# A change to a kernel

A Trainium2 kernel in raw Bass. Each change is traced through the code before it is run; then its result is given, and at the end why.

## The inputs

From the reference program:

~~~python
D_MODEL = 2048
BATCH = 1
SEQ = 256
DEPTH = 1
GLA_W = 3 * D_MODEL // 8
MLSTM_W = 3 * D_MODEL // 8
SGU_W = D_MODEL - GLA_W - MLSTM_W
GLA_HEADS = 4
GLA_DV = GLA_W // GLA_HEADS
GLA_DK = GLA_DV // 2
GLA_GATE_RANK = 16
GLA_GATE_TAU = 16.0
MLSTM_HEADS = 4
MLSTM_DV = MLSTM_W // MLSTM_HEADS
MLSTM_DK = MLSTM_DV // 2
CONV_WIDTH = 4
SGU_GROUPS = 4
SGU_CH = SGU_W // SGU_GROUPS
SGU_BLOCK = 128
REC_CHUNK = 64
D_FF = -(-8 * D_MODEL // 768) * 256
EPS = 1e-6
kernel_name = "hymba_style_gla_mlstm_gmlp_hybrid"
_drawn_inputs = setup_inputs
def setup_inputs(seed: int = 0) -> dict:
    key = jax.random.key(seed)
    ks = jax.random.split(key, 20)
    L, D = DEPTH, D_MODEL
    nrm = lambda k, shape, scale: jax.random.normal(k, shape, jnp.float32) * scale
    p = sum(_proj_sizes())
    gk = GLA_HEADS * GLA_DK
    mk = MLSTM_HEADS * MLSTM_DK
    return {
        "x": nrm(ks[0], (BATCH, SEQ, D), 1.0),
        "norm_mix": 1.0 + nrm(ks[1], (L, D), 0.1),
        "w_in": nrm(ks[2], (L, D, p), D ** -0.5),
        "gla_a2": nrm(ks[3], (L, GLA_GATE_RANK, gk), GLA_GATE_RANK ** -0.5),
        "gla_ab": nrm(ks[4], (L, gk), 0.1),
        "gla_norm": 1.0 + nrm(ks[5], (L, GLA_W), 0.1),
        "ml_conv": nrm(ks[6], (L, CONV_WIDTH, 2 * mk), CONV_WIDTH ** -0.5),
        "ml_ib": nrm(ks[7], (L, MLSTM_HEADS), 0.1),
        "ml_fb": 3.0 + 3.0 * jax.random.uniform(ks[8], (L, MLSTM_HEADS), jnp.float32),
        "ml_norm": 1.0 + nrm(ks[9], (L, MLSTM_W), 0.1),
        "sgu_ln_g": 1.0 + nrm(ks[10], (L, SGU_W), 0.1),
        "sgu_ln_b": nrm(ks[11], (L, SGU_W), 0.1),
        "sgu_w": nrm(ks[12], (L, SGU_GROUPS, SGU_BLOCK, SGU_BLOCK), SGU_BLOCK ** -0.5),
        "sgu_b": 1.0 + nrm(ks[13], (L, SGU_GROUPS, SGU_BLOCK), 0.1),
        "w_out": nrm(ks[14], (L, D, D), D ** -0.5),
        "norm_ffn": 1.0 + nrm(ks[15], (L, D), 0.1),
        "w_gu": nrm(ks[16], (L, D, 2 * D_FF), D ** -0.5),
        "w_down": nrm(ks[17], (L, D_FF, D), D_FF ** -0.5),
        "norm_final": 1.0 + nrm(ks[18], (D,), 0.1),
    }
def setup_inputs(seed=0):
    import zlib
    import numpy as np
    out = dict(_drawn_inputs(seed))
    spreads = {}
    factors = {'gla_ab': 3.929, 'ml_ib': 64.0, 'sgu_ln_b': 2.737}
    for name, (base, spread) in spreads.items():
        noise = np.random.default_rng([zlib.crc32(name.encode()), seed]).standard_normal(out[name].shape)
        drawn = base * np.exp(spread * noise) if base else spread * noise
        out[name] = __import__('jax').numpy.asarray(drawn.astype(out[name].dtype))
    for name, factor in factors.items():
        out[name] = (out[name] * factor).astype(out[name].dtype)
    return out
~~~

## The kernel

This version passes the check below. Parts that the changes do not touch are left out, as marked.

~~~python
from contextlib import ExitStack
import concourse.bass as bass
from concourse import mybir
F32 = mybir.dt.float32
F32R = mybir.dt.float32r
I8 = mybir.dt.int8
ALU = mybir.AluOpType
ACT = mybir.ActivationFunctionType
AX_X = mybir.AxisListType.X
P = 128
D = 2048
T = 256
NB = T // P
# ... lines 14 to 20 left out
FF = 5632
EPS = 1e-6
KC = D // P
FC = FF // P
GW = 512
UC = 2
R = 4
# ... lines 28 to 32 left out
IN_GROUPS = [(GQ, GW, 0), (GW, GW, GW), (2048, 272, 2048), (1024, GW, 1024), (1536, GW, 1536),
# ... lines 34 to 36 left out
UPG = KC // UC
UPD = FC // UC
NG_IN, NG_OUT, NG_FF, NG_DN = len(IN_GROUPS), D // GW, FF // GW, D // GW
# ... lines 40 to 45 stand in the diff
CONV_AT = [79, 84, 88, 93]
# ... lines 47 to 61 stand in the diff
        between = odd[len(lead):len(lead) + SUMMED - 1]
        rest = sorted(set(range(UPD)) - set(range(0, 2 * SUMMED, 2)) - set(lead) - set(between))
        groups = [("pair", k) for k in lead]
# ... lines 65 to 71 left out
        for kind, k in groups:
# ... lines 73 to 77 left out
SLOT_OF = {}
for _kind, _half, _k, _q, _v in DOWN:
    SLOT_OF[_q] = _v
# ... lines 81 to 88 left out
def hybrid_layer(nc, x, norm_mix, w_in, gla_a2, gla_ab, gla_norm, ml_conv, ml_ib, ml_fb, ml_norm,
                 sgu_ln_g, sgu_ln_b, sgu_w, sgu_b, w_out, norm_ffn, w_gu, w_down, norm_final, out):
    ctx = ExitStack()
    with ctx:
        def sb(name, shape, dt=F32, where=None, align=32):
            return (where or ctx).enter_context(nc.sbuf_tensor(name, shape, dt, align_bytes=align))
        sems = {}
        def sem(name):
            if name not in sems:
                sems[name] = ctx.enter_context(nc.semaphore(name))
            return sems[name]
        ident = sb("ident", [P, P])
# ... lines 101 to 103 left out
        ss_h, ms_h, rs_h = stat[:, 6:14], stat[:, 14:16], stat[:, 16:18]
        half_rs_h, half_rs2_h = stat[:, 18:20], stat[:, 20:22]
# ... lines 106 to 120 left out
        raw = sb("raw", [P, R, UC * GW], align=1024)
        w_hi = sb("w_hi", [P, R, UC * GW], F32R)
        w_lo = sb("w_lo", [P, R, UC * GW], F32R)
        wide = ExitStack()
        hT_hi = sb("hT_hi", [P, KC, T], F32R, wide)
        hT_lo = sb("hT_lo", [P, KC, T], F32R, wide)
        wide.close()
# ... lines 128 to 134 stand in the diff
        tok = sb("tok", [P, NB, TOKW], where=early)
        qT = sb("qT", [DK, H, T], where=early)
        kT = sb("kT", [DK, H, T], where=early)
# ... lines 138 to 150 left out
        late = ExitStack()
        actT_hi = sb("actT_hi", [P, FC, T], F32R, late, align=1024)
        actT_lo = sb("actT_lo", [P, FC, T], F32R, late, align=1024)
        gate_s = sb("gate_s", [P, NB, GW], where=late)
        act_tok = sb("act_tok", [P, NB, GW], where=late)
        s_lo = sb("s_lo", [P, SUMMED, 2, P], F32R, late, align=512)
        late.close()
        plain = ExitStack()
        actT_hi32 = sb("actT_hi32", [P, FC, T], F32, plain, align=1024)
        actT_lo32 = sb("actT_lo32", [P, FC, T], F32, plain, align=1024)
        sb("plain_gap", [P, 2 * NB, GW], F32, plain)
        s_32 = sb("s_32", [P, SUMMED, 2, P], F32, plain, align=512)
        plain.close()
        xin = tok[:, :, :].rearrange("p b n -> p (b n)")[:, 0:NB * D].rearrange("p (b n) -> p b n", b=NB)
# ... lines 165 to 192 left out
        acc = ctx.enter_context(nc.psum_tensor("acc", [P, 4, GW], F32))
        mx = ctx.enter_context(nc.psum_tensor("mx", [P, 4, GW], F32))
        loaded = [sem(f"w_loaded{s}") for s in range(R)]
        hi_ready, lo_ready, unit_used = sem("w_hi_ready"), sem("w_lo_ready"), sem("unit_used")
        def weights(w, row0, c0, width):
            return w[row0:row0 + UC * P, bass.ds(c0, width)].rearrange("(k p) n -> p k n", p=P)
        block = ctx.enter_context(nc.Block())
        @block.sync
        def _(sp):
            def load(w, u, slot, row0, c0, width, first=False):
                if not first:
                    sp.wait_ge(lo_ready, u - R + 1)
# ... lines 205 to 229 stand in the diff
                if kind in ("pair", "seven"):
                    load_down(2 * half, k, q)
# ... lines 232 to 241 left out
        def _(pool):
# ... lines 243 to 300 left out
            pool.wait_ge(sem("mix_lo"), MIXED_B)
            for b in range(NB):
# ... lines 303 to 309 stand in the diff
                rsqrt_mean(rs_f[:, b:b + 1], ms_f[:, b:b + 1], tot_f[:, b:b + 1], D, EPS, sem("rs_f_ready"))
        @block.scalar
        def _(act):
            act.wait_ge(sem("ident_ready"), 1)
            act.activation(stat[:, 88:89], ident[:, 0:1], ACT.Copy).then_inc(sem("table_warm"), 1)
            def high(u, slot, width, uses, fresh=False):
                act.wait_ge(loaded[slot], uses)
                if not fresh:
                    act.wait_ge(unit_used, u - R + 1)
                act.activation(w_hi[:, slot, 0:UC * width], raw[:, slot, 0:UC * width], ACT.Copy)\
                   .then_inc(hi_ready, 1)
# ... lines 321 to 327 left out
            def evacuate(g):
                _c0, width, at = IN_GROUPS[g]
# ... lines 330 to 353 left out
                    act.wait_ge(sem("residual_added"), 2 * n + b + 1)
# ... lines 355 to 358 left out
            def out_high(n):
                act.wait_ge(sem("x1T_psum"), n + 1)
                for i in range(2):
                    transposed_high((n % 2) * 2 + i, 4 * n + 2 * i, hT_hi, lambda c: cols[:, KC + c:KC + c + 1],
                                    sem("h2T_hi_ready"))
            act.wait_ge(sem("cols_ready"), 1)
# ... lines 365 to 380 stand in the diff
                if u == 19:
                    act.wait_ge(sem("sguT_psum"), 1)
                    act.activation(sguT, mx[:, 3, :].rearrange("p (g s) -> p g s", g=H), ACT.Copy)\
# ... lines 384 to 459 left out
            def gate_tanh(used, gates_read=None):
                act.wait_ge(unit_used, used)
                if gates_read is not None:
                    act.wait_ge(sem("act_ready"), gates_read)
                for b in range(NB):
                    act.activation(gate_s[:, b, :], acc[:, b, :], ACT.Tanh, scale=half_rs_h[:, b:b + 1])\
                       .then_inc(sem("gate_tanh"), 1)
            def act_high(groups, c):
# ... lines 468 to 489 stand in the diff
                    act.activation(junk_f[:, 0:GW], x1[:, b, n * GW:(n + 1) * GW], ACT.Square,
                                   accum_out=ss_f[:, b * NG_DN + n:b * NG_DN + n + 1]).then_inc(sem("f_squared"), 1)
                    act.wait_ge(sem("f_squared"), 2 * n + b + 1)
            def down_high(v, q, c0=0):
                act.wait_ge(loaded[q % R], 16 * (q // R + 1))
                act.wait_ge(unit_used, v - R + 1)
                act.activation(w_hi[:, v % R, c0:UC * GW], raw[:, q % R, c0:UC * GW], ACT.Copy).then_inc(hi_ready, 1)
            def sum_high(v, src, made):
                act.wait_ge(sem("w_sums"), made)
# ... lines 499 to 505 stand in the diff
            sevens = 0
            for i, (kind, half, k, q, v) in enumerate(DOWN):
# ... lines 508 to 530 left out
        def _(dve):
            chain = [0]
            def step(ins):
                chain[0] += 1
                ins.then_inc(sem("dve_chain"), 1)
            def settle():
                dve.wait_ge(sem("dve_chain"), chain[0])
            def low(u, slot, width):
                dve.wait_ge(hi_ready, u + 1)
                dve.tensor_tensor(w_lo[:, slot, 0:UC * width], raw[:, slot, 0:UC * width],
                                  w_hi[:, slot, 0:UC * width].bitcast(F32), ALU.subtract).then_inc(lo_ready, 1)
# ... lines 542 to 549 left out
            dve.wait_ge(sem("colsT_psum"), 1)
            dve.tensor_copy(cols[:, 0:KC], acc[:, 2, 0:KC]).then_inc(sem("cols_ready"), 1)
# ... lines 552 to 560 stand in the diff
                for h in range(H):
                    step(dve.tensor_scalar(cum[:, h, :], mx[0:DK, 2 + h // 2, (h % 2) * T:(h % 2 + 1) * T],
                                           cols96[:, h:h + 1], None, ALU.add))
# ... lines 564 to 612 left out
            def out_add(n):
                dve.wait_ge(unit_used, OUT_DONE[n])
                dve.wait_ge(sem("x_again"), 16 * NB)
                for b in range(NB):
                    dst = x1[:, b, n * GW:(n + 1) * GW]
                    dve.tensor_tensor(dst, acc[:, 2 * (n % 2) + b, :], dst, ALU.add).then_inc(sem("residual_added"), 1)
            def out_low(n):
                for i in range(2):
# ... lines 621 to 627 stand in the diff
                    dve.wait_ge(sem("rowsT_psum"), 1)
                    dve.tensor_copy(cols[:, KC:2 * KC + H], mx[:, 0, 0:KC + H]).then_inc(sem("rowsT_read"), 1)
# ... lines 630 to 707 left out
                if u in CONV_AT:
# ... lines 709 to 713 left out
                    for tap in range(1, 4):
                        for c, dst in pair:
                            dve.wait_ge(sem("dve_chain"), chain[0] - 1 if tap < 3 or c % 2 == 0 else chain[0])
                            w = cols96[:, H + 8 * tap + c:H + 8 * tap + c + 1]
                            ins = dve.scalar_tensor_tensor(out=dst, in0=mraw[:, c, tap:tap + T], scalar=w, in1=dst,
# ... lines 719 to 740 left out
                for at, buf, col, name in ((AT_V, gl_v, 0, "v"), (AT_U, gl_u, MQ, "u")):
                    for b in range(NB):
# ... lines 743 to 748 left out
                        if u == at + 4 + b:
                            dve.wait_ge(sem(f"gelu_tanh_{name}"), b + 1)
                            ins = dve.scalar_tensor_tensor(out=src, in0=buf(b), scalar=1.0, in1=src,
# ... lines 752 to 829 left out
            def gated(tanhs):
                for b in range(NB):
# ... lines 832 to 842 stand in the diff
                       .then_inc(sem("act_ready"), 1)
            def act_low(groups, c, summed=False):
                dve.wait_ge(sem("act_hi"), groups)
                d = bass.ds(c, 4)
                dve.tensor_tensor(actT_lo[:, d, :].rearrange("p c t -> p (c t)"), mx[:, 0:2, :].rearrange("p k n -> p (k n)"),
                                  actT_hi[:, d, :].rearrange("p c t -> p (c t)").bitcast(F32), ALU.subtract)\
                   .then_inc(sem("act_lo_made" if summed else "act_lo"), 1)
            def act_sums(j, g):
                a11, a12_, a21_, a22_ = (mx[:, 0, c * P:(c + 1) * P] for c in (0, 2, 1, 3))
                s1, s3 = (s_32[:, g, i, :].rearrange("p g n -> p (g n)") for i in range(2))
                c = bass.ds(j * 4 - 4, 1)
                s2, s4 = (t[:, c, P:2 * P].rearrange("p c t -> p (c t)") for t in (actT_hi32, actT_lo32))
                dve.wait_ge(sem("act_lo_made"), j)
                dve.tensor_copy(s4, a21_).then_inc(sem("a21_kept"), 1)
                dve.wait_ge(sem("a21_kept"), j)
                dve.tensor_tensor(s1, a22_, s4, ALU.add).then_inc(sem("s1_made"), 1)
                dve.tensor_tensor(s3, a11, s4, ALU.subtract).then_inc(sem("s3_made"), 1)
                dve.wait_ge(sem("s1_made"), j)
                dve.scalar_tensor_tensor(out=s2, in0=a11, scalar=-1.0, in1=s1, op0=ALU.mult, op1=ALU.add).then_inc(sem("s2_made"), 1)
# ... lines 862 to 897 stand in the diff
                else:
                    dve.wait_ge(unit_used, used)
                dst = x1[:, b, n * GW:(n + 1) * GW]
                dve.tensor_tensor(dst, acc[:, 2 * (n % 2) + b, :], dst, ALU.add).then_inc(sem("residual_added"), 1)
# ... lines 902 to 917 left out
                    dve.wait_ge(sem("act_ready"), 2 * NG_FF)
# ... lines 919 to 924 left out
                dve.wait_ge(sem("actT_psum"), NG_FF)
# ... lines 926 to 930 left out
            def summand_low(batch):
                for i, (hi, lo, s) in enumerate(summands(*SPLIT[batch])):
                    dve.wait_ge(sem("s_hi_ready"), 3 * batch + i + 1)
                    dve.tensor_tensor(lo, s, hi.bitcast(F32), ALU.subtract).then_inc(sem("s_lo_ready"), 1)
            def folded_parts(half):
                x = [[x1[:, b, (2 * half + i) * GW:(2 * half + i + 1) * GW] for i in range(2)] for b in range(NB)]
                return x, gate_s[:, 0, :], gate_s[:, 1, :]
            def fold_banks(half, used):
# ... lines 939 to 944 stand in the diff
                step(dve.tensor_tensor(x[1][1], p5, x[1][1], ALU.add))
                settle()
                step(dve.tensor_tensor(t6, p1, t6, ALU.add))
                settle()
                dve.tensor_tensor(t7, p7, t6, ALU.add).then_inc(sem("folded"), 1)
            def fold_sums(half):
                x, t6, t7 = folded_parts(half)
# ... lines 952 to 957 left out
            for i, (kind, half, k, q, v) in enumerate(DOWN):
# ... lines 959 to 961 left out
                        weight_sums(q, 2 * sevens, earlier)
                    earlier = v
# ... lines 964 to 970 stand in the diff
                        for b in range(NB):
                            down_add(0, b, v - 2)
# ... lines 973 to 1007 left out
        def _(pe):
            def transpose(dst, src, n):
                return pe.transpose(dst, src, ident[0:n, 0:n])
            def unit_block(b, slot, width, hi, lo, c, bank, first, last):
                for i in range(UC):
                    o = acc[:, bank + b, 0:width]
                    tb = slice(b * P, (b + 1) * P)
# ... lines 1015 to 1019 left out
            def unit(u, slot, *rest):
                pe.wait_ge(lo_ready, u + 1)
                for b in range(NB):
                    ins = unit_block(b, slot, *rest)
                ins.then_inc(unit_used, 1)
# ... lines 1025 to 1036 left out
            def x_transposed(b):
                if b >= 4:
                    pe.wait_ge(sem("hT_lo_ready"), 2 * (b - 3))
                for t in range(NB):
                    if b % 2 == 0:
                        pe.wait_ge(sem(f"x_loaded{t}{b // 2}"), 16)
                    for i in range(2):
# ... lines 1044 to 1055 stand in the diff
                        for b in range(NB):
                            ins = transpose(mx[0:DK, 2 * s + h // 2, (h % 2) * T + b * P:(h % 2) * T + (b + 1) * P],
                                            tok[:, b, c0 + h * DK:c0 + (h + 1) * DK], P)
# ... lines 1059 to 1085 left out
            def x1_transposed(n):
                pe.wait_ge(sem("residual_added"), 2 * (n + 1))
                if n < 2:
                    pe.wait_ge(sem("mix_lo"), MIXED_B)
                else:
                    pe.wait_ge(sem("h2T_lo_ready"), 4 * (n - 1))
                for i in range(4):
                    for b in range(NB):
                        c = 4 * n + i
                        ins = transpose(mx[:, (n % 2) * 2 + i // 2, (i % 2) * T + b * P:(i % 2) * T + (b + 1) * P],
                                        x1[:, b, c * P:(c + 1) * P], P)
                ins.then_inc(sem("x1T_psum"), 1)
            for u in range(U_FF):
# ... lines 1099 to 1108 left out
                else:
# ... lines 1110 to 1112 left out
                    if not done:
                        if n < 2:
                            pe.wait_ge(sem("in_out"), 2 * (NG_IN - 1 + n))
                        else:
# ... lines 1117 to 1125 stand in the diff
                    transpose(mx[:, 0, 0:KC + H], rowsA, KC + H)
                    transpose(mx[0:DK, 1, 0:H + 32], rowsB, H + 32).then_inc(sem("rowsT_psum"), 1)
# ... lines 1128 to 1237 left out
            def act_transposed(ready, banks_read=None):
                pe.wait_ge(sem("act_ready"), ready)
                if banks_read is not None:
                    pe.wait_ge(sem("act_lo"), banks_read)
                for i in range(4):
                    for b in range(NB):
# ... lines 1244 to 1272 stand in the diff
                opened.add((half, bank))
                o = (acc if bank < 4 else mx)[:, bank % 4, :]
# ... lines 1275 to 1277 left out
            def down_unit(v, k, half, right, last):
                pe.wait_ge(lo_ready, v + 1)
# ... lines 1280 to 1285 left out
            def down_seven(v, k, half, last, first):
                g = k // 2
                s1, s3 = ((s_hi[:, g, i, :], s_lo[:, g, i, :]) for i in range(2))
                s2, s4 = ((s_hi[:, g, 2 + i, :], t[:, 4 * g, P:2 * P]) for i, t in enumerate((actT_hi, actT_lo)))
                a11, a12_, a22_ = ((actT_hi[:, c, tb], actT_lo[:, c, tb])
                                   for c, tb in ((2 * k, slice(0, P)), (2 * k + 1, slice(0, P)), (2 * k + 1, slice(P, 2 * P))))
                def w(slot, i):
                    return w_hi[:, slot % R, i * GW:(i + 1) * GW], w_lo[:, slot % R, i * GW:(i + 1) * GW]
                pe.wait_ge(lo_ready, v + 1)
                if first:
                    pe.wait_ge(sem("act_lo"), NG_FF)
# ... lines 1297 to 1301 left out
                    pe.wait_ge(sem("residual_added"), 2 * NG_OUT + 1)
# ... lines 1303 to 1305 left out
                    pe.wait_ge(sem("residual_added"), 2 * NG_OUT + 3)
# ... lines 1307 to 1313 left out
            pe.wait_ge(sem("act_lo"), NG_FF - 1)
            pe.wait_ge(sem("gate_used"), 2 * NG_FF)
# ... lines 1316 to 1321 left out
                        pe.wait_ge(sem("act_lo"), NG_FF)
# ... lines 1323 to 1325 left out
                        pe.wait_ge(sem("act_ready"), 2 * NG_FF)
                    if i == FIRST_RIGHT + 1:
                        pe.wait_ge(sem("residual_added"), 2 * NG_OUT + 4)
# ... lines 1329 to 1361 left out
~~~

## The check

Each version is built for the chip and then run in the instruction-level simulator with its race detector on. The run must end, and the outputs must be finite and agree with the reference within bounds. A version can fail by a data race, a semaphore race, a deadlock, NaN or inf, wrong values, a read of memory that it has not written, or a refusal by the build. The simulator fills memory that was never written with NaN and refuses most reads of bytes that still belong to an earlier tile.

## Change 1, to the kernel above

~~~diff
--- before.py
+++ after.py
@@ -40,6 +40,12 @@
 U_OUT = NG_IN * UPG
 U_FF = U_OUT + NG_OUT * UPG
 U_DN = U_FF + NG_FF * 2 * UPG
+FF_ORDER = [("gate", 2, 0, 0), ("gate", 3, 1, 1), ("seven", 0, 2, 2), ("gate", 4, 4, 6), ("gate", 5, 5, 7),
+            ("seven", 1, 6, 8), ("gate", 6, 8, 12), ("gate", 7, 9, 13)] + [("up", k, 8 + k, 12 + k) for k in range(2, UPG)]
+FF_SLOTS = 20
+FF_BASE = U_FF + 2 * UPG - FF_SLOTS
+FF_SLOT_OF = [-4, -3, -2, -1] + [v + d for kind, _k, _i, v in FF_ORDER for d in ((0, 1) if kind == "seven" else (0,))]
+V_DN = FF_BASE + FF_SLOTS * NG_FF
 MIX_A, MIX_C, MIX_B = [0, 1, 2], [6, 7], [3, 4, 5]
 LEVEL_AT, AT_O_A, AT_OT_A = 38, 70, 82
 AT_IF, AT_RAW, AT_AM, AT_MB = 66, 74, 78, 87
@@ -47,15 +53,15 @@
 AT_V, AT_U, AT_LN, AT_MIXED, AT_OT_C = 76, 87, (83, 85), 88, 93
 AT_TANH, AT_SC, AT_O_B, AT_OT_B, AT_MO = 95, 96, 99, 103, 100
 MIXED_A, MIXED_C, MIXED_B = 6, 10, 16
-WARM = 8
+WARM, WARM_X, WARM_W = 8, 4, 5
+X_AHEAD = {0: (0,), 2: (1,), 4: (2, 3)}
 LAST = 3
-START_UNITS = [0, 1, 4, 5]
 OUT_ORDER = [(n, k) for n in (0, 1) for k in MIX_A + MIX_C] + [(n, k) for n in (0, 1) for k in MIX_B] \
     + [(n, k) for n in (2, 3) for k in range(UPG)]
 OUT_DONE = [U_OUT + max(i for i, (m, _k) in enumerate(OUT_ORDER) if m == n) + 1 for n in range(NG_OUT)]
 SUMMED = 9
 def down_order():
-    out, q, v = [], U_DN, U_DN
+    out, q, v = [], U_DN, V_DN
     odd = [1, 3, 5, 7, 9, 11, 13, 15, 17, 19]
     for half in range(2):
         lead = odd[:2] if half == 0 else []
@@ -128,7 +134,13 @@
         s_hi = sb("s_hi", [P, 10, 4, P], F32R)
         nf_row = sb("nf_row", [P, D])
         junk_f = sb("junk_f", [P, 2 * GW])
-        x1 = sb("x1", [P, NB, D])
+        resid = ExitStack()
+        x1 = sb("x1", [P, NB, D], where=resid)
+        resid.close()
+        ff_sum = sb("ff_sum", [P, 2, UC, GW])
+        ff_hi = sb("ff_hi", [P, UC, 4, P], F32R)
+        ff_lo = sb("ff_lo", [P, UC, 4, P], F32R)
+        x1_kept = nc.dram_tensor("x1_kept", (T, D), F32, kind="Internal").ap()
         early = ExitStack()
         mixT_hi = sb("mixT_hi", [P, KC, T], F32R, early, align=1024)
         mixT_lo = sb("mixT_lo", [P, KC, T], F32R, early, align=1024)
@@ -205,25 +217,32 @@
                 sp.dma_start(raw[:, slot, 0:UC * width].rearrange("p (k n) -> p k n", k=UC),
                              weights(w, row0, c0, width)).then_inc(loaded[slot], 16)
             sp.dma_start(rowsN[:, :], norm_mix.rearrange("(c p) -> c p", p=P)).then_inc(sem("norm_loaded"), 16)
-            for q in range(4):
-                for b in range(NB):
-                    sp.dma_start(xin[:, b, q * GW:(q + 1) * GW],
-                                 x[b * P:(b + 1) * P, q * GW:(q + 1) * GW]).then_inc(sem(f"x_loaded{b}{q}"), 16)
-                c0, width, _at = IN_GROUPS[0]
-                load(w_in, q, q, q * UC * P, c0, width, first=True)
-            for u in range(R, U_OUT):
+            for u in range(U_OUT):
+                for q in X_AHEAD.get(u, ()):
+                    for b in range(NB):
+                        sp.dma_start(xin[:, b, q * GW:(q + 1) * GW],
+                                     x[b * P:(b + 1) * P, q * GW:(q + 1) * GW]).then_inc(sem(f"x_loaded{b}{q}"), 16)
                 c0, width, _at = IN_GROUPS[u // UPG]
-                load(w_in, u, u % R, (u % UPG) * UC * P, c0, width)
+                load(w_in, u, u % R, (u % UPG) * UC * P, c0, width, first=u < R)
             u = U_OUT
             for n, k in OUT_ORDER:
                 load(w_out, u, u % R, k * UC * P, n * GW, GW)
                 u += 1
-            with sp.Fori(0, NG_FF) as j:
-                for k in range(2 * UPG):
-                    load(w_gu, j * (2 * UPG) + (U_FF + k), k % R, (k % UPG) * UC * P,
-                         j * GW + (FF if k >= UPG else 0), GW)
+            for k in range(2 * UPG):
+                load(w_gu, U_FF + k, k % R, (k % UPG) * UC * P, FF if k >= UPG else 0, GW)
+            def load_ff(j, k, i, up):
+                sp.wait_ge(lo_ready, j * FF_SLOTS + (FF_BASE + FF_SLOT_OF[i] + 1))
+                sp.dma_start(raw[:, i % R, :].rearrange("p (k n) -> p k n", k=UC),
+                             weights(w_gu, k * UC * P, j * GW + (FF if up else 0), GW)).then_inc(loaded[i % R], 16)
+            for j in range(1, NG_FF):
+                for kind, k, i, _v in FF_ORDER:
+                    if kind == "seven":
+                        load_ff(j, k, i, False)
+                        load_ff(j, k, i + 1, True)
+                    else:
+                        load_ff(j, k, i, kind == "up")
             def load_down(n, k, q):
-                sp.wait_ge(lo_ready, SLOT_OF.get(q - R, q - R) + 1)
+                sp.wait_ge(lo_ready, SLOT_OF.get(q - R, V_DN + q - R - U_DN) + 1)
                 sp.dma_start(raw[:, q % R, :].rearrange("p (k n) -> p k n", k=UC),
                              weights(w_down, k * UC * P, n * GW, GW)).then_inc(loaded[q % R], 16)
             for kind, half, k, q, _v in DOWN:
@@ -303,7 +322,14 @@
                 pool.dma_start(x1[:, b, :], x[b * P:(b + 1) * P, :]).then_inc(sem("x_again"), 16)
             pool.wait_ge(sem("tot_h_ready"), 1)
             rsqrt_mean(rs_h, ms_h, tot_h, D, EPS, sem("rs_h_ready"))
-            pool.wait_ge(unit_used, U_DN)
+            pool.wait_ge(sem("residual_added"), 2 * NG_OUT)
+            for b in range(NB):
+                pool.dma_start(x1_kept[b * P:(b + 1) * P, :], x1[:, b, :]).then_inc(sem("x1_stored"), 16)
+            pool.wait_ge(unit_used, V_DN)
+            pool.wait_ge(sem("gate_used"), 2 * NG_FF)
+            pool.wait_ge(sem("x1_stored"), 16 * NB)
+            for b in range(NB):
+                pool.dma_start(x1[:, b, :], x1_kept[b * P:(b + 1) * P, :]).then_inc(sem("x1_back"), 16)
             pool.dma_start(nf_row[:, :], norm_final.partition_broadcast(P)).then_inc(sem("nf_loaded"), 16)
             for b in range(NB):
                 pool.wait_ge(sem("tot_f_ready"), b + 1)
@@ -365,16 +391,14 @@
             for b in range(KC // 2):
                 act.wait_ge(sem("xT_psum"), b + 1)
                 transposed_high(b % 4, 2 * b, hT_hi, lambda c: cols[:, c:c + 1], sem("hT_hi_ready"))
-                if b in START_UNITS:
-                    k = START_UNITS.index(b)
-                    high(k, k, GW, 16, fresh=True)
-            for u in range(R, U_FF):
+                high(b, b % R, GW, 16 * (b // R + 1), fresh=b < R)
+            for u in range(UPG, U_FF):
                 g = u // UPG
                 high(u, u % R, IN_GROUPS[g][1] if g < NG_IN else GW, 16 * (u // R + 1))
                 if u % UPG == 3 and 1 <= g <= NG_IN:
                     evacuate(g - 1)
-                if u in (5, 6):
-                    b = u - 5
+                if u in (8, 9):
+                    b = u - 8
                     act.activation(junk, xin[:, b, :], ACT.Square, accum_out=ss_x[:, b:b + 1])\
                        .then_inc(sem("x_squared"), 1)
                     act.wait_ge(sem("x_squared"), b + 1)
@@ -468,22 +492,46 @@
                 act.wait_ge(sem("actT_psum"), groups)
                 act.activation(actT_hi[:, bass.ds(c, 4), :].rearrange("p c t -> p (c t)"),
                                mx[:, 0:2, :].rearrange("p k n -> p (k n)"), ACT.Copy).then_inc(sem("act_hi"), 1)
-            def gate_up(j, peeled):
+            def first_gate_up():
                 for k in range(2 * UPG):
-                    high(j * (2 * UPG) + (U_FF + k), k % R, GW, j * (16 * 2 * UPG // R) + 16 * ((U_FF + k) // R + 1))
-                    if peeled and k == 3:
+                    high(U_FF + k, k % R, GW, 16 * ((U_FF + k) // R + 1))
+                    if k == 3:
                         out_squares(NG_OUT - 1)
-                    if peeled and k == 6:
+                    if k == 6:
                         out_high(NG_OUT - 1)
-                    if k == 9 and not peeled:
-                        act_high(j, j * 4 - 4)
                     if k == 11:
-                        if peeled:
-                            act.wait_ge(sem("rs_h2_ready"), 1)
-                        gate_tanh(j * (2 * UPG) + (U_FF + UPG), None if peeled else j * 2)
-            gate_up(0, True)
+                        act.wait_ge(sem("rs_h2_ready"), 1)
+                        gate_tanh(U_FF + UPG)
+                act.wait_ge(sem("ff_sums_made"), 4)
+                act.activation(ff_hi[:, :, :, :].rearrange("p k s n -> p (k s n)"),
+                               ff_sum[:, 1, :, :].rearrange("p k n -> p (k n)"), ACT.Copy).then_inc(sem("ff_hi_ready"), 1)
+            def ff_high(j, i, v, c0=0):
+                act.wait_ge(loaded[i % R], j * (16 * 2 * UPG // R) + 16 * ((U_FF + i) // R + 1))
+                act.wait_ge(unit_used, j * FF_SLOTS + (FF_BASE + v - R + 1))
+                act.activation(w_hi[:, v % R, c0:UC * GW], raw[:, i % R, c0:UC * GW], ACT.Copy).then_inc(hi_ready, 1)
+            def ff_sum_high(j, d, v, made):
+                act.wait_ge(sem("ff_w_sums"), j * 4 + (made - 4))
+                act.wait_ge(unit_used, j * FF_SLOTS + (FF_BASE + v - R + 1))
+                act.activation(w_hi[:, v % R, :], ff_sum[:, d, :, :].rearrange("p k n -> p (k n)"), ACT.Copy)\
+                   .then_inc(hi_ready, 1)
+            def gate_up(j):
+                for kind, k, i, v in FF_ORDER:
+                    if kind == "up" and k == 3:
+                        act.wait_ge(unit_used, j * FF_SLOTS + (FF_BASE + 12))
+                        act.activation(ff_sum[:, 0, 0, :], mx[:, 2, :], ACT.Copy).then_inc(sem("p1_kept"), 1)
+                    ff_high(j, i, v)
+                    if kind == "seven":
+                        ff_high(j, i + 1, v + 1, GW)
+                        ff_sum_high(j, 0, v + 2, 2 * k + 1)
+                        if k == 0:
+                            act_high(j, j * 4 - 4)
+                        ff_sum_high(j, 1, v + 3, 2 * k + 2)
+                    if kind == "up" and k == 5:
+                        act.wait_ge(sem("gate_folded"), j * 2)
+                        gate_tanh(j * FF_SLOTS + (FF_BASE + 14), j * 2)
+            first_gate_up()
             with act.Fori(1, NG_FF) as j:
-                gate_up(j, False)
+                gate_up(j)
             def down_squares(n):
                 for b in range(NB):
                     act.wait_ge(sem("residual_added"), 2 * NG_OUT + 2 * n + b + 1)
@@ -499,7 +547,7 @@
                 act.wait_ge(unit_used, v - R + 1)
                 act.activation(w_hi[:, v % R, :], src[:, :, :].rearrange("p k n -> p (k n)"), ACT.Copy).then_inc(hi_ready, 1)
             def summand_high(g0, g1):
-                act.wait_ge(unit_used, U_DN)
+                act.wait_ge(unit_used, V_DN)
                 act.wait_ge(sem("act_lo"), NG_FF - 1)
                 for hi, _lo, s in summands(g0, g1):
                     act.activation(hi, s, ACT.Copy).then_inc(sem("s_hi_ready"), 1)
@@ -552,9 +600,7 @@
             for b in range(KC // 2):
                 dve.wait_ge(sem("hT_hi_ready"), 2 * (b + 1))
                 transposed_low(b % 4, 2 * b, hT_hi, hT_lo, lambda c: cols[:, c:c + 1], sem("hT_lo_ready"))
-                if b in START_UNITS:
-                    k = START_UNITS.index(b)
-                    low(k, k, GW)
+                low(b, b % R, GW)
             def gla_logsig():
                 dve.wait_ge(sem("gla_pre_psum"), 1)
                 dve.wait_ge(sem("rowsT_read"), 2)
@@ -621,7 +667,7 @@
                     dve.wait_ge(sem("h2T_hi_ready"), 4 * n + 2 * i + 2)
                     transposed_low((n % 2) * 2 + i, 4 * n + 2 * i, hT_hi, hT_lo, lambda c: cols[:, KC + c:KC + c + 1],
                                    sem("h2T_lo_ready"))
-            for u in range(R, U_FF):
+            for u in range(UPG, U_FF):
                 g = u // UPG
                 low(u, u % R, IN_GROUPS[g][1] if g < NG_IN else GW)
                 if u == 13:
@@ -832,11 +878,26 @@
                     dve.wait_ge(sem("gate_tanh"), tanhs + b + 1)
                     dve.scalar_tensor_tensor(out=gate_s[:, b, :], in0=gate_s[:, b, :], scalar=1.0, in1=acc[:, b, :],
                                              op0=ALU.add, op1=ALU.mult).then_inc(sem("gate_used"), 1)
-            def activate(used, gates_done, transposed=None):
+            def up_part(b):
+                return junk_f[:, b * GW:(b + 1) * GW]
+            def activate_folded(groups, used):
+                for b in range(NB):
+                    if b == 0:
+                        dve.wait_ge(sem("up_block0"), groups)
+                        dve.wait_ge(sem("up_folded"), groups * 2)
+                    else:
+                        dve.wait_ge(unit_used, used)
+                    dve.tensor_tensor(up_part(b), acc[:, 2 + b, :], up_part(b), ALU.add).then_inc(sem("up_whole"), 1)
+                    if b == 0:
+                        dve.wait_ge(sem("gate_used"), groups * 2 + 2)
+                        dve.wait_ge(sem("actT_psum"), groups)
+                    dve.wait_ge(sem("up_whole"), groups * 2 + (b - 1))
+                    dve.scalar_tensor_tensor(out=act_tok[:, b, :], in0=up_part(b), scalar=half_rs2_h[:, b:b + 1],
+                                             in1=gate_s[:, b, :], op0=ALU.mult, op1=ALU.mult)\
+                       .then_inc(sem("act_ready"), 1)
+            def activate(used, gates_done):
                 dve.wait_ge(unit_used, used)
                 dve.wait_ge(sem("gate_used"), gates_done)
-                if transposed is not None:
-                    dve.wait_ge(sem("actT_psum"), transposed)
                 for b in range(NB):
                     dve.scalar_tensor_tensor(out=act_tok[:, b, :], in0=acc[:, 2 + b, :], scalar=half_rs2_h[:, b:b + 1],
                                              in1=gate_s[:, b, :], op0=ALU.mult, op1=ALU.mult)\
@@ -862,36 +923,121 @@
                 dve.wait_ge(sem("s2_made"), j)
                 dve.wait_ge(sem("s3_made"), j)
                 dve.tensor_tensor(s4, a12_, s2, ALU.subtract).then_inc(sem("act_lo"), 1)
-            def gate_up(j, peeled, after_first=False, summed=True):
+            def ff_summands():
+                dve.wait_ge(sem("x1_stored"), 16 * NB)
+                dve.wait_ge(sem("x1T_psum"), NG_OUT)
+                dve.wait_ge(sem("h2T_lo_ready"), KC)
+                full = ff_sum[:, 0, :, :].rearrange("p k n -> p (k n)")
+                tiles = full.rearrange("p (k c b n) -> p k c b n", k=UC, c=2, b=NB)
+                a11, a21_, a12_, a22_ = (tiles[:, :, c, b, :] for c in range(2) for b in range(NB))
+                s1, s3, s2, s4 = (ff_sum[:, 1, :, :].rearrange("p k (s n) -> p k s n", s=4)[:, :, i, :] for i in range(4))
+                step(dve.tensor_tensor(full, hT_hi[:, 0:4, :].rearrange("p c t -> p (c t)").bitcast(F32),
+                                       hT_lo[:, 0:4, :].rearrange("p c t -> p (c t)").bitcast(F32), ALU.add))
+                settle()
+                dve.tensor_tensor(s1, a21_, a22_, ALU.add).then_inc(sem("ff_sums_made"), 1)
+                dve.tensor_tensor(s3, a11, a21_, ALU.subtract).then_inc(sem("ff_sums_made"), 1)
+                dve.wait_ge(sem("ff_sums_made"), 1)
+                dve.tensor_tensor(s2, s1, a11, ALU.subtract).then_inc(sem("ff_sums_made"), 1)
+                dve.wait_ge(sem("ff_sums_made"), 3)
+                dve.tensor_tensor(s4, a12_, s2, ALU.subtract).then_inc(sem("ff_sums_made"), 1)
+            def ff_summands_low():
+                dve.wait_ge(sem("ff_hi_ready"), 1)
+                flat = ff_hi[:, :, :, :].rearrange("p k s n -> p (k s n)").bitcast(F32)
+                dve.tensor_tensor(ff_lo[:, :, :, :].rearrange("p k s n -> p (k s n)"),
+                                  ff_sum[:, 1, :, :].rearrange("p k n -> p (k n)"), flat, ALU.subtract)\
+                   .then_inc(sem("ff_lo_ready"), 1)
+            def first_gate_up():
                 for k in range(2 * UPG):
-                    low(j * (2 * UPG) + (U_FF + k), k % R, GW)
-                    if peeled and k == 3:
+                    low(U_FF + k, k % R, GW)
+                    if k == 3:
                         out_add(NG_OUT - 1)
-                    if peeled and k == 6:
+                    if k == 6:
                         out_low(NG_OUT - 1)
                         dve.wait_ge(sem("h_squared"), 2 * NG_OUT)
                         dve.tensor_reduce(out=tot_h, in_=ss_h.rearrange("p (b n) -> p b n", b=NB), axis=AX_X,
                                           op=ALU.add).then_inc(sem("tot_h_ready"), 1)
-                    if k == 3 and not peeled:
-                        activate(j * (2 * UPG) + U_FF, j * 2, None if after_first else j - 1)
-                    if k == 9 and not peeled:
-                        act_low(j, j * 4 - 4, summed)
-                        if summed:
-                            act_sums(j, bass.ds(j - 1, 1))
                     if k == 11:
-                        if peeled:
-                            dve.wait_ge(sem("rs_h_ready"), 1)
-                            step(dve.tensor_tensor(half_rs2_h, rs_h, rs_h, ALU.mult))
-                            dve.tensor_scalar(half_rs_h, rs_h, 0.5, None, ALU.mult).then_inc(sem("rs_h2_ready"), 1)
-                            settle()
-                            step(dve.tensor_scalar(half_rs2_h, half_rs2_h, 0.5, None, ALU.mult))
-                            settle()
-                        gated(j * 2)
-            gate_up(0, True)
-            gate_up(1, False, True)
+                        dve.wait_ge(sem("rs_h_ready"), 1)
+                        step(dve.tensor_tensor(half_rs2_h, rs_h, rs_h, ALU.mult))
+                        dve.tensor_scalar(half_rs_h, rs_h, 0.5, None, ALU.mult).then_inc(sem("rs_h2_ready"), 1)
+                        settle()
+                        step(dve.tensor_scalar(half_rs2_h, half_rs2_h, 0.5, None, ALU.mult))
+                        settle()
+                        gated(0)
+                    if k == 13:
+                        ff_summands()
+                ff_summands_low()
+            def ff_low(j, i, v, c0=0):
+                dve.wait_ge(hi_ready, j * FF_SLOTS + (FF_BASE + v + 1))
+                dve.tensor_tensor(w_lo[:, v % R, c0:UC * GW], raw[:, i % R, c0:UC * GW],
+                                  w_hi[:, v % R, c0:UC * GW].bitcast(F32), ALU.subtract).then_inc(lo_ready, 1)
+            def ff_sum_low(j, d, v):
+                dve.wait_ge(hi_ready, j * FF_SLOTS + (FF_BASE + v + 1))
+                dve.tensor_tensor(w_lo[:, v % R, :], ff_sum[:, d, :, :].rearrange("p k n -> p (k n)"),
+                                  w_hi[:, v % R, :].bitcast(F32), ALU.subtract).then_inc(lo_ready, 1)
+            def ff_weight_sums(j, i, k, opening=False):
+                a = i % R
+                for slot in range(2):
+                    dve.wait_ge(loaded[a + slot], j * (16 * 2 * UPG // R) + 16 * ((U_FF + i) // R + 1))
+                if k == 1:
+                    dve.wait_ge(lo_ready, j * FF_SLOTS + (FF_BASE + 6))
+                elif opening:
+                    dve.wait_ge(sem("ff_lo_ready"), 1)
+                else:
+                    dve.wait_ge(sem("gate_folded"), j * 2 - 2)
+                dve.tensor_tensor(ff_sum[:, 0, :, :], raw[:, a + 1, :].rearrange("p (k n) -> p k n", k=UC),
+                                  raw[:, a:a + 2, 0:GW], ALU.subtract).then_inc(sem("ff_w_sums"), 1)
+                dve.wait_ge(sem("ff_w_sums"), j * 4 + (2 * k - 3))
+                dve.tensor_tensor(ff_sum[:, 1, 0, :], raw[:, a + 1, GW:2 * GW], ff_sum[:, 0, 0, :], ALU.subtract)\
+                   .then_inc(sem("ff_t2"), 1)
+                dve.wait_ge(sem("ff_t2"), j * 2 + (k - 1))
+                dve.tensor_tensor(ff_sum[:, 1, 1, :], raw[:, a, GW:2 * GW], ff_sum[:, 1, 0, :], ALU.subtract)\
+                   .then_inc(sem("ff_w_sums"), 1)
+            p1, t6, t7 = (ff_sum[:, i // 2, i % 2, :] for i in range(3))
+            def fold_up(j):
+                dve.wait_ge(unit_used, j * FF_SLOTS + (FF_BASE + 12))
+                dve.wait_ge(sem("p1_kept"), j)
+                dve.tensor_tensor(t6, mx[:, 3, :], p1, ALU.add).then_inc(sem("t6_made"), 1)
+                dve.wait_ge(sem("t6_made"), j)
+                dve.tensor_tensor(t7, mx[:, 1, :], t6, ALU.add).then_inc(sem("t7_made"), 1)
+                dve.wait_ge(sem("act_ready"), j * 2)
+                dve.tensor_tensor(up_part(0), mx[:, 0, :], t6, ALU.add).then_inc(sem("up_folded"), 1)
+                dve.wait_ge(sem("t7_made"), j)
+                dve.tensor_tensor(up_part(1), mx[:, 0, :], t7, ALU.add).then_inc(sem("up_folded"), 1)
+            def fold_gate(j):
+                dve.wait_ge(unit_used, j * FF_SLOTS + (FF_BASE + 14))
+                dve.tensor_tensor(acc[:, 0, :], acc[:, 0, :], p1, ALU.add).then_inc(sem("gate_folded"), 1)
+                dve.tensor_tensor(acc[:, 1, :], acc[:, 1, :], t7, ALU.add).then_inc(sem("gate_folded"), 1)
+            def gate_up(j, opening=False, summed=True):
+                for kind, k, i, v in FF_ORDER:
+                    if kind == "seven":
+                        ff_weight_sums(j, i, k, opening)
+                    ff_low(j, i, v)
+                    if kind == "seven":
+                        if k == 0:
+                            if opening:
+                                activate(FF_SLOTS + FF_BASE, 2)
+                            else:
+                                activate_folded(j - 1, j * FF_SLOTS + FF_BASE)
+                        ff_low(j, i + 1, v + 1, GW)
+                        ff_sum_low(j, 0, v + 2)
+                        if k == 0:
+                            act_low(j, j * 4 - 4, summed)
+                            if summed:
+                                act_sums(j, bass.ds(j - 1, 1))
+                        ff_sum_low(j, 1, v + 3)
+                    if kind == "up":
+                        if k == 2:
+                            fold_up(j)
+                        if k == 5:
+                            fold_gate(j)
+                        if k == 6:
+                            gated(j * 2)
+            first_gate_up()
+            gate_up(1, True)
             with dve.Fori(2, SUMMED + 1) as j:
-                gate_up(j, False)
-            gate_up(SUMMED + 1, False, summed=False)
+                gate_up(j)
+            gate_up(SUMMED + 1, summed=False)
             def down_add(n, b, used):
                 if n == NG_DN - 1 and b == 0:
                     dve.wait_ge(sem("last_block0"), 1)
@@ -939,6 +1085,7 @@
                 p1, p5, p6, p7 = (mx[:, i, :] for i in range(4))
                 x, t6, t7 = folded_parts(half)
                 dve.wait_ge(unit_used, used)
+                dve.wait_ge(sem("x1_back"), 16 * NB)
                 step(dve.tensor_copy(t6, p6))
                 step(dve.tensor_tensor(x[0][0], p1, x[0][0], ALU.add))
                 step(dve.tensor_tensor(x[0][1], p5, x[0][1], ALU.add))
@@ -964,7 +1111,7 @@
                 down_low(v, q)
                 if kind == "pair":
                     if i == 1:
-                        activate(U_DN, 2 * NG_FF, NG_FF - 1)
+                        activate_folded(NG_FF - 1, V_DN)
                     down_low(v + 1, q + 1)
                 if kind == "seven":
                     if i == FIRST_RIGHT:
@@ -1044,12 +1191,16 @@
                         c = 2 * b + i
                         ins = transpose(mx[:, b % 4, i * T + t * P:i * T + (t + 1) * P], xin[:, t, c * P:(c + 1) * P], P)
                 ins.then_inc(sem("xT_psum"), 1)
-            for _ in range(WARM):
-                pe.matmul(acc[:, 3, 0:P], ident[:, :], ident[:, :], start=True, stop=True)
+            def keep_warm(n):
+                for _ in range(n):
+                    pe.matmul(acc[:, 3, 0:P], ident[:, :], ident[:, :], start=True, stop=True)
+            keep_warm(WARM)
             pe.wait_ge(sem("norm_loaded"), 16)
             transpose(acc[:, 2, 0:KC], rowsN, KC).then_inc(sem("colsT_psum"), 1)
-            for b in range(4):
-                x_transposed(b)
+            keep_warm(WARM_X)
+            x_transposed(0)
+            x_transposed(1)
+            keep_warm(WARM_W)
             def heads_transposed(q0, k0, done):
                 for s, c0 in enumerate((q0, k0)):
                     for h in range(H):
@@ -1117,9 +1268,8 @@
                             pe.wait_ge(sem("residual_added"), 2 * (n - 1))
                     pe.wait_ge(sem("mix_lo"), MIXED_A if k in MIX_A else MIXED_C if k in MIX_C else MIXED_B)
                     unit(u, u % R, GW, mixT_hi, mixT_lo, UC * k, 2 * (n % 2), not done, len(done) == UPG - 1)
-                if u < 2:
-                    x_transposed(4 + 2 * u)
-                    x_transposed(5 + 2 * u)
+                if u < UPG - 2:
+                    x_transposed(u + 2)
                 if u == 9:
                     pe.wait_ge(sem("rows_loaded"), 16 * 4)
                     pe.wait_ge(sem("hT_lo_ready"), KC)
@@ -1244,29 +1394,68 @@
                         ins = transpose(mx[:, i // 2, (i % 2) * T + b * P:(i % 2) * T + (b + 1) * P],
                                         act_tok[:, b, i * P:(i + 1) * P], P)
                 ins.then_inc(sem("actT_psum"), 1)
-            def gate_up(j, peeled, after_first=False):
+            def first_gate_up():
                 for k in range(2 * UPG):
-                    if k == 0 and not peeled:
+                    if k == 0:
+                        pe.wait_ge(sem("residual_added"), 2 * (NG_OUT - 1))
+                    if k == UPG:
+                        pe.wait_ge(sem("residual_added"), 2 * NG_OUT)
+                    if k < UPG:
+                        pe.wait_ge(sem("h2T_lo_ready"), UC * (k + 1))
+                    unit(U_FF + k, k % R, GW, hT_hi, hT_lo, UC * (k % UPG), 2 * (k // UPG), k % UPG == 0, k % UPG == UPG - 1)
+                    if k == 2:
+                        x1_transposed(NG_OUT - 1)
+            def ff_product(o, a, w, first, last):
+                pe.matmul(o, a[0], w[0], start=first, stop=False)
+                pe.matmul(o, a[0], w[1], start=False, stop=False)
+                return pe.matmul(o, a[1], w[0], start=False, stop=last)
+            def ff_seven(j, k, v):
+                def w(d, i):
+                    return tuple(t[:, (v + d) % R, i * GW:(i + 1) * GW] for t in (w_hi, w_lo))
+                s1, s3, s2, s4 = ((ff_hi[:, k, i, :], ff_lo[:, k, i, :]) for i in range(4))
+                a11, a12_, a22_ = ((hT_hi[:, c, tb], hT_lo[:, c, tb])
+                                   for c, tb in ((2 * k, slice(0, P)), (2 * k + 1, slice(0, P)), (2 * k + 1, slice(P, 2 * P))))
+                first, last = k == 0, k == 1
+                pe.wait_ge(lo_ready, j * FF_SLOTS + (FF_BASE + v + 1))
+                ff_product(mx[:, 2, :], a11, w(0, 0), first, last)
+                ff_product(acc[:, 0, :], a12_, w(0, 1), False, False).then_inc(unit_used, 1)
+                pe.wait_ge(lo_ready, j * FF_SLOTS + (FF_BASE + v + 2))
+                ff_product(acc[:, 2, :], s4, w(1, 1), first, False).then_inc(unit_used, 1)
+                pe.wait_ge(lo_ready, j * FF_SLOTS + (FF_BASE + v + 3))
+                if k == 0:
+                    pe.wait_ge(sem("act_lo"), j)
+                ff_product(mx[:, 0, :], s1, w(2, 0), first, last)
+                ff_product(mx[:, 1, :], s3, w(2, 1), first, last).then_inc(unit_used, 1)
+                pe.wait_ge(lo_ready, j * FF_SLOTS + (FF_BASE + v + 4))
+                ff_product(mx[:, 3, :], s2, w(3, 0), first, last)
+                ff_product(acc[:, 1, :], a22_, w(3, 1), False, False).then_inc(unit_used, 1)
+            def ff_unit(j, k, v, up):
+                pe.wait_ge(lo_ready, j * FF_SLOTS + (FF_BASE + v + 1))
+                for b in range(NB):
+                    for c in range(UC):
+                        a = [t[:, UC * k + c, b * P:(b + 1) * P] for t in (hT_hi, hT_lo)]
+                        w = [t[:, v % R, c * GW:(c + 1) * GW] for t in (w_hi, w_lo)]
+                        ins = ff_product(acc[:, 2 * up + b, :], a, w, (not up or b == 1) and k == 2 and c == 0,
+                                         k == UPG - 1 and c == UC - 1)
+                    if up and k == UPG - 1 and b == 0:
+                        ins.then_inc(sem("up_block0"), 1)
+                ins.then_inc(unit_used, 1)
+            def gate_up(j, opening=False):
+                for kind, k, _i, v in FF_ORDER:
+                    if v == 0:
                         pe.wait_ge(sem("gate_used"), j * 2)
-                    if k == UPG and not peeled:
-                        pe.wait_ge(sem("act_ready"), j * 2)
-                    if peeled:
-                        if k == 0:
-                            pe.wait_ge(sem("residual_added"), 2 * (NG_OUT - 1))
-                        if k == UPG:
-                            pe.wait_ge(sem("residual_added"), 2 * NG_OUT)
-                        if k < UPG:
-                            pe.wait_ge(sem("h2T_lo_ready"), UC * (k + 1))
-                    unit(j * (2 * UPG) + (U_FF + k), k % R, GW, hT_hi, hT_lo, UC * (k % UPG), 2 * (k // UPG),
-                         k % UPG == 0, k % UPG == UPG - 1)
-                    if peeled and k == 2:
-                        x1_transposed(NG_OUT - 1)
-                    if k == 5 and not peeled:
-                        act_transposed(j * 2, None if after_first else j - 1)
-            gate_up(0, True)
-            gate_up(1, False, True)
+                    if kind == "seven":
+                        if opening and k == 0:
+                            pe.wait_ge(sem("ff_lo_ready"), 1)
+                        ff_seven(j, k, v)
+                    else:
+                        ff_unit(j, k, v, kind == "up")
+                    if v == 0:
+                        act_transposed(j * 2, None if opening else j - 1)
+            first_gate_up()
+            gate_up(1, True)
             with pe.Fori(2, NG_FF) as j:
-                gate_up(j, False)
+                gate_up(j)
             opened = set()
             def product(bank, a, w, half, last):
                 first = (half, bank) not in opened
~~~

### Trace

1. Hunks in order.
 - Constants: FF_ORDER, FF_SLOTS=20, FF_BASE, FF_SLOT_OF, V_DN, X_AHEAD and the WARM counts; `down_order` starts v at V_DN.
 - SBUF: `x1` goes into a closed stack; `ff_sum`, `ff_hi`, `ff_lo` follow it; DRAM `x1_kept`.
 - sync: x and w_in loads interleaved; w_gu loads unrolled; new default in `load_down`.
 - pool: x1 stored (`x1_stored`) and fetched back (`x1_back`).
 - act: one `high` per start block, squares at u 8 and 9, new `gate_up`, `p1_kept`.
 - dve: `activate_folded`, `ff_summands`, `ff_weight_sums`, `fold_up`, `fold_gate`; `x1_back` wait in `fold_banks`.
 - pe: start order; `ff_seven`, `ff_unit`; banks acc 0-3 and mx 0-3.

2. Slot counts. A group has v = 0,1 | 2-5 | 6,7 | 8-11 | 12,13 | 14-19, which is 20. FF_BASE = U_FF-4, so j=1 starts at U_FF+16, right after the sixteen first-group units. V_DN = U_FF-4+220 = U_FF+16+200. All bases are multiples of 4, so `v % R` and `i % R` keep phase. A seven increments `unit_used` four times, `hi_ready` four times (two `ff_high`, two `ff_sum_high`) and `lo_ready` four times.

3. Raw slots. Load i waits for FF_SLOT_OF[i], the v of load i-4: i=0 gives -4 (the previous group's v=16, or unit U_FF+12 for j=1), i=6 gives 2, i=7 gives 3, i=10 gives 8, i=15 gives 13. Could load 6 overwrite raw[2] before the weight sums read it? The last sum that reads raw[2] is issued before `ff_low(j, i, v)`, whose increment is awaited. The Trainium skill's VectorE page describes each op waiting for the pipe to drain, and its warning concerns read-after-write rather than this read-then-overwrite. Moreover slot v=2's `ff_low` follows a sum that waited on `ff_t2`. Loaded counts grow 64 per group per slot, matching four loads. Down loads: q=U_DN gives V_DN-4+1, the final group's v=16. Closed.

4. The algebra. With B11,B21 gate rows and B12,B22 up rows, `ff_sum[0]` is T1=B12-B11 and T3=B22-B12; `ff_sum[1]` is T2=B22-T1 and B21-T2. PE: mx2=A11·B11, acc0 gets A12·B21, acc2 gets S4·B22, mx0=S1·T1, mx1=S3·T3, mx3=S2·T2, acc1 gets A22·(B21-T2). `fold_up` makes t6=P1+P6, t7=t6+P7, up0=P5+t6, up1=P5+t7; `fold_gate` adds P1 and t7. This is Winograd's form with P4's sign taken into the weights. The tile split gives A11, A21, A12, A22 in the generator's order, and ff_hi stores s1,s3,s2,s4 as `ff_seven` unpacks them.

5. Accumulation starts. Gate k=2 opens acc0 and acc1 at v=0. acc2 is opened by seven 0 at v=3, and `(not up or b == 1)` keeps up unit k=2 from reopening it. acc3 opens at v=14. mx banks open in seven 0 and close in seven 1. No group has its bits cleared midway.

6. x1 overlay. x1 is 2·2048·4 = 16384 bytes; ff_sum 8192 + ff_hi 4096 + ff_lo 4096 = 16384. Later addresses do not move. Is x1 dead before `full` is written? `x1_stored` 32 covers both stores, `x1T_psum` the transposes, and the k==6 `h_squared` wait the squares. Pool stores only after `residual_added` 8. Pool passes `tot_h_ready` (dve k==6) before dve reaches k==13, so no cycle.

7. ff_sum chain. s2 waits `ff_sums_made` 1, s4 waits 3, act waits 4, and j=1's weight sums follow `ff_lo_ready`, itself after `ff_hi_ready`. Per group `ff_w_sums` counts 1,2,3,4: for j=1 the waits are 1 (k=0), 3 (k=1), act 1,2,3,4. j=2: 5..8. `ff_t2` waits 1,2 then 3,4. The k=1 sums wait for `lo_ready` FF_BASE+6, so v=4 and v=5 are split by both engines. The next group's k=0 sums wait `gate_folded` 2j-2, after p1 and t7 are read. Act's p1 copy waits for slot 11 used, which implies its low was made.

8. mx traffic. `act_transposed` at j overwrites mx0,1, read by fold_up(j-1); it waits `act_ready` 2j, issued after those folds. Seven 0 writes mx0 after `act_lo` j, so act_high, act_low and act_sums are done. mx2 and mx3 follow `gate_used` 2j, which follows both readers. Act reads mx2 while dve waits on `p1_kept`; PE leaves mx after slot 11.

9. acc traffic. `activate_folded` reads acc2 after `up_block0`, when PE has only acc3 left to write in that group; acc3 waits for the whole group. PE's next write of acc2, v=3, needs a low issued after activation. `fold_gate` and tanh use acc0,1 after slot 13, while PE uses acc2,3. v=0 waits `gate_used`.

10. Middle group j=5, `activate_folded(4)`: up_folded 8, gate_used 10, actT_psum 4, up_whole 7 then 8, act_ready ends at 10. `fold_up(5)` waits act_ready 10 before overwriting up_part. `gate_tanh` waits the same 10 before writing gate_s. All match.

11. Cycle hunt. PE does v0, then waits act_ready 2j. Dve reaches activation after ff_low v=2, which needs only earlier slots. Act's v=4 high needs v0 used, then actT_psum; dve's act_low precedes ff_sum_low v=5; PE waits act_lo before slot 4's products, having only used lo_ready v=4. Act's p1 copy comes before its v=15 high, and dve waits for it after low v=14. Every chain ends in earlier work. Last group: `gate_up(SUMMED + 1, summed=False)` is j=10, and `activate_folded(10)` runs at i==1.

12. Start. Unit u uses chunks 2u,2u+1; its low follows transposed_low of block u. PE orders unit 0, block 2, unit 1, block 3, up to unit 5, block 7. Act's high 4 waits `unit_used` 1, already issued before block 4. Squares at u 8,9 precede evacuation at u=11, which overwrites xin on the same engine. The PE lines before the unit call are left out.

13. Return of x1. Pool waits unit_used V_DN (ff_hi, ff_lo readers), gate_used 22 (folds) and x1_stored 32, then reloads. `fold_banks` waits for `x1_back` 32. `down_add(0, b, v-2)` at FIRST_RIGHT also touches x1 without its own wait. Half 1 has no lead pairs, so its opening seven fits FIRST_RIGHT, after half 0's sevens. The fold call's place is left out; nothing printed puts it later. junk_f is rewritten by down squares only after later residual_added counts.

14. Operands: each new VectorE op has at most one PSUM tensor and writes fp32 or float32r; matmul outputs fill one bank; Pool touches only SBUF and DRAM.

15. No fault stands. The riskiest access is the x1 bytes reused by ff_sum and reloaded, closed by `dve.wait_ge(sem("x1_stored"), 16 * NB)` and `dve.wait_ge(sem("x1_back"), 16 * NB)`. The residual doubt is the unseen fold call and start lines. The forecast is a pass.

Verdict before the run: it passes the check (chance of passing: 80 in 100).

### Result

The version failed with a data race.

~~~text
RaceCondition: Single-core race (core 0)
WRITE(junk_f) without proper synchronization with prior op READ(hT_lo) which is PE instruction #2125, but this WRITE is only synchronized with PE instructions through #2122.
Prior Instruction I-6241 :  PE Matmult out=[dt.float32@acc_set:[[2048, 128], [1, 512]]] in=[dt.float32r@w_hi_set:[[4096, 128], [1, 512]], dt.float32r@hT_lo_set+3072:[[4096, 128], [1, 128]]] start_tensor_calc=False stop_tensor_calc=False tile_size=(128, 128) tile_position=(0, 0) 
Current Instruction I-2988 : DVE TensorTensor wait:S[act_ready]>=2 out=[dt.float32@junk_f_set:[[1024, 128], [1, 512]]] in=[dt.float32@mx_set:[[2048, 128], [1, 512]], dt.float32@ff_sum_set+512:[[2048, 128], [1, 512]]] op=AluOpType.add  update:S[up_folded]++1
~~~

## Trying a fix

DVE's write of `junk_f` in group 1's `fold_up` (`act_ready` 2, `ff_sum` at 512 being `t6`) waits for PE only through #2122, the end of slot 11. #2125 is the third product of the slot 12 gate unit: k=6, `hT_lo` element 3072, chunk 12. After `wide.close()`, `s_hi` takes 20480 bytes and `nf_row` 8192, so the 4096 bytes of `junk_f` start at 28672 of the 32768 that `hT_hi` and `hT_lo` fill. They are `hT_lo` chunks 12 to 15, which every group reads. The change set this off with `return junk_f[:, b * GW:(b + 1) * GW]`. A wait would still leave those chunks destroyed. The sums need 4096 bytes free through all groups; no scratch in x1's bytes remains. `actT_hi32` chunks 40 to 43 fit exactly and wait for the last `act_high`. Both halves and all users go through `up_part`.

~~~diff
--- before.py
+++ after.py
@@ -880,5 +880,5 @@
                                              op0=ALU.add, op1=ALU.mult).then_inc(sem("gate_used"), 1)
             def up_part(b):
-                return junk_f[:, b * GW:(b + 1) * GW]
+                return actT_hi32[:, FC - 4 + 2 * b:FC - 2 + 2 * b, :].rearrange("p c t -> p (c t)")
             def activate_folded(groups, used):
                 for b in range(NB):
~~~

Two chunks of 256 hold one 512-column sum, and no space is added. Groups 1 to 10 fill only chunks 0 to 39. The last `act_high` follows `actT_psum`, hence `act_ready` 22, after both sums are read. Earlier use of these bytes is likely `tok`, whose readers precede the unit, `p1_kept` and `rs_h_ready` waits. What remains is a second fault in the folds, the x1 return or the left-out tail, which the race may have hidden. Chance of passing: 77 in 100.

The patched version passed the check.

The run confirms that moving `up_part` off `junk_f` removes the race, and the outputs agree with the reference; the patched version was not run on a chip. The patch cures the fault, with no wait added. The try rests on left-out lines, among them the readers of `tok` and the call of the last `act_high`, so the pass is the evidence there. A separate tile in `late` is another cure, if its 4096 bytes fit; the total is left out.

## Why change 1 failed

The rule is the checker's: a write must be ordered after an earlier read of the same bytes, and here more reads follow in every group. In the earlier passing kernel, the printed writes of `junk_f` are the down squares, after the last `hT_lo` read. A chip would multiply by up sums where low parts belong, so it would be harmed (not run).

The trace in hindsight. Step 10 is where it went wrong. It checked that `fold_up(5)` "waits act_ready 10 before overwriting up_part", so it ordered the buffer only against its own DVE readers and took `junk_f` as free memory. Step 6 summed the x1 overlay alone and never asked what lies under `junk_f`, the third allocation after `wide.close()`. Step 13 treated `junk_f` only as a later scratch for the squares.

The printed shapes and the order of the allocations were enough to find the owner of those bytes, and `ff_unit` with k=6 and k=7 names the chunks that are still read.

Step 15 therefore ranked the wrong access as riskiest. The patched version leaves the x1 waits it named as they were, and passes.

Step 3 also has a wrong number, apart from this race: it says i=15 gives 13. `FF_SLOT_OF[15]` is the v of load 11, which is up unit k=3 at v=15, so it is 15.

To carry over. When a change gives an existing scratch buffer a new, earlier use, add up the allocations from the last closed stack to find whose bytes it shares. Check that the owner's earlier reads are ordered before the new write, and that no later read still needs the old contents. Here the owner was read in every group, so ordering the write after one read could not have helped.
